# A change to a kernel

A Trainium2 kernel in Tile. Each change is traced through the code before it is run; then its result is given, and at the end why.

## The inputs

From the reference program:

~~~python
D_MODEL = 1024
BATCH = 1
SEQ = 1024
DEPTH = 1
HEAD_DIM = 64
ROPE_THETA = 10000.0
NORM_EPS = 1e-6
NEG_INF = -1e30
FORCE_SCORE = 1e9
DIFF_HEADS = 4
DIFF_VDIM = 2 * HEAD_DIM
DIFF_Q_BLOCK = 128
NSA_HEADS = 8
NSA_KV_GROUPS = 2
NSA_HPG = NSA_HEADS // NSA_KV_GROUPS
CMP_LEN = 32
CMP_STRIDE = 16
CMP_HIDDEN = 4 * HEAD_DIM
SEL_LEN = 64
SEL_TOPK = 16
WINDOW = 512
NSA_Q_BLOCK = 64
D_FF = int(math.ceil(8 * D_MODEL / 3 / 256)) * 256
DIFF_QK = DIFF_HEADS * 2 * HEAD_DIM
DIFF_V = DIFF_HEADS * DIFF_VDIM
NSA_Q = NSA_HEADS * HEAD_DIM
NSA_KV = NSA_KV_GROUPS * HEAD_DIM
NSA_GATES = 3 * NSA_HEADS
MERGE_GATES = 2 * D_MODEL
IN_SPLITS = (DIFF_QK, DIFF_QK, DIFF_V, NSA_Q, NSA_KV, NSA_KV, NSA_KV, NSA_KV, NSA_KV, NSA_KV, NSA_GATES, MERGE_GATES)
IN_DIM = sum(IN_SPLITS)
A_WIDTH = DIFF_V
B_WIDTH = NSA_HEADS * HEAD_DIM
kernel_name = "hybrid_diffattn_nsa_block"
_drawn_inputs = setup_inputs
def setup_inputs(seed: int = 0) -> dict:
    key = jax.random.key(seed)
    ks = jax.random.split(key, 22)
    def nrm(k, shape, scale):
        return jax.random.normal(k, shape, jnp.float32) * scale
    return {
        "x": nrm(ks[0], (BATCH, SEQ, D_MODEL), 1.0),
        "positions": jnp.tile(jnp.arange(SEQ, dtype=jnp.int32)[None, :], (BATCH, 1)),
        "attn_norm_g": 1.0 + nrm(ks[1], (DEPTH, D_MODEL), 0.02),
        "w_in": nrm(ks[2], (DEPTH, D_MODEL, IN_DIM), D_MODEL ** -0.5),
        "diff_lambda": nrm(ks[3], (DEPTH, 4, HEAD_DIM), 0.1),
        "diff_subln_g": 1.0 + nrm(ks[4], (DEPTH, DIFF_VDIM), 0.02),
        "cmp_pe_k": nrm(ks[5], (DEPTH, CMP_LEN, HEAD_DIM), 0.1),
        "cmp_pe_v": nrm(ks[6], (DEPTH, CMP_LEN, HEAD_DIM), 0.1),
        "cmp_k_w1": nrm(ks[7], (DEPTH, CMP_LEN * HEAD_DIM, CMP_HIDDEN), (CMP_LEN * HEAD_DIM) ** -0.5),
        "cmp_k_w2": nrm(ks[8], (DEPTH, CMP_HIDDEN, HEAD_DIM), CMP_HIDDEN ** -0.5),
        "cmp_v_w1": nrm(ks[9], (DEPTH, CMP_LEN * HEAD_DIM, CMP_HIDDEN), (CMP_LEN * HEAD_DIM) ** -0.5),
        "cmp_v_w2": nrm(ks[10], (DEPTH, CMP_HIDDEN, HEAD_DIM), CMP_HIDDEN ** -0.5),
        "w_branch_a": nrm(ks[11], (DEPTH, A_WIDTH, D_MODEL), A_WIDTH ** -0.5),
        "w_branch_b": nrm(ks[12], (DEPTH, B_WIDTH, D_MODEL), B_WIDTH ** -0.5),
        "w_out": nrm(ks[13], (DEPTH, D_MODEL, D_MODEL), D_MODEL ** -0.5),
        "ffn_norm_g": 1.0 + nrm(ks[14], (DEPTH, D_MODEL), 0.02),
        "w_gate": nrm(ks[15], (DEPTH, D_MODEL, D_FF), D_MODEL ** -0.5),
        "w_up": nrm(ks[16], (DEPTH, D_MODEL, D_FF), D_MODEL ** -0.5),
        "w_down": nrm(ks[17], (DEPTH, D_FF, D_MODEL), D_FF ** -0.5),
        "final_norm_g": 1.0 + nrm(ks[18], (D_MODEL,), 0.02),
    }
def setup_inputs(seed=0):
    import zlib
    import numpy as np
    out = dict(_drawn_inputs(seed))
    spreads = {}
    factors = {'attn_norm_g': 3.133,
     'diff_lambda': 8.0,
     'diff_subln_g': 6.299,
     'cmp_pe_k': 8.0,
     'cmp_pe_v': 3.65,
     'cmp_k_w1': 2.866,
     'cmp_k_w2': 2.907,
     'ffn_norm_g': 4.174,
     'final_norm_g': 2.9}
    for name, (base, spread) in spreads.items():
        noise = np.random.default_rng([zlib.crc32(name.encode()), seed]).standard_normal(out[name].shape)
        drawn = base * np.exp(spread * noise) if base else spread * noise
        out[name] = jnp.asarray(drawn.astype(out[name].dtype))
    for name, factor in factors.items():
        out[name] = (out[name] * factor).astype(out[name].dtype)
    return out
~~~

## The kernel

This version passes the check below. Parts that the changes do not touch are left out, as marked.

~~~python
import math
from contextlib import ExitStack
import concourse.bass as bass
import concourse.tile as tile
from concourse import mybir
from concourse._compat import with_exitstack
F32 = mybir.dt.float32
R = mybir.dt.float32r
I32 = mybir.dt.int32
BF = mybir.dt.bfloat16
AF = mybir.ActivationFunctionType
OP = mybir.AluOpType
AX = mybir.AxisListType.X
PSUM = bass.MemoryType.PSUM
S = 1024
OPTB = lambda br, j: False
SCA = lambda br, j: False
JORD = (3, 0, 2, 1)
MGF = lambda n, N: N * ((n + 1) / N) ** 1.0
TK = dict(schedule_with_timeline_sim=True)
D = 1024
NT = S // 128
KD = D // 128
HD = 64
DH = 4
NH = 8
NC = 63
DFF = 2816
NF = DFF // 128
EPS = 1e-6
BIG = 1e30
LAM_INIT = 0.8 - 0.6 * math.exp(-0.3 * 0)
QSCALE = -(HD ** -0.5)
COL_DQ, COL_DK, COL_DV, COL_NQ = 0, 512, 1024, 1536
COL_KC, COL_KS, COL_GATE, COL_MG = 2048, 2304, 2816, 2840
INV_FREQ = [1.0, 0.7498942017555237, 0.5623413324356079, 0.4216965138912201, 0.3162277638912201,
# ... lines 37 to 43 left out
def pieces(value, bits, n):
    out, rest = [], value
    for _ in range(n):
        e = math.floor(math.log2(rest)) - bits + 1
        p = math.floor(rest / 2.0 ** e) * 2.0 ** e
        out.append(p)
        rest -= p
    return out
def bcast_rows(ap, n, extra=()):
    return bass.AP(tensor=ap.tensor, offset=ap.offset, ap=[[0, 128], [1, n]])
@with_exitstack
def hybrid_block(ctx: ExitStack, tc: tile.TileContext, x, positions, attn_norm_g, w_in, diff_lambda,
                 diff_subln_g, cmp_pe_k, cmp_pe_v, cmp_k_w1, cmp_k_w2, cmp_v_w1, cmp_v_w2, w_branch_a,
                 w_branch_b, w_out, ffn_norm_g, w_gate, w_up, w_down, final_norm_g, out):
    nc = tc.nc
    V, A, G, T = nc.vector, nc.scalar, nc.gpsimd, nc.tensor
    x, out = x[0], out[0]
    w_in, w_branch_a, w_branch_b, w_out = w_in[0], w_branch_a[0], w_branch_b[0], w_out[0]
    w_gate, w_up, w_down = w_gate[0], w_up[0], w_down[0]
    mg_dram = [tc.dram_tile((128, S), F32, name="mgd%d" % i) for i in range(2 * KD)]
    ya_dram = [tc.dram_tile((128, S), F32, name="yad%d" % i) for i in range(DH)]
    def pool(name, bufs=1, **kw):
        return tc.tile_pool(name=name, bufs=bufs, reuse_waits="tile", **kw)
    const = ctx.enter_context(pool("const"))
    ident = const.tile([128, 128], F32, name="ident")
    G.memset(ident, 0.0)
    G.affine_select(ident, ident, pattern=[[-1, 128]], compare_op=OP.not_equal, fill=1.0, base=0,
                    channel_multiplier=1)
    causal = const.tile([128, 128], F32, name="causal")
    winmask = const.tile([128, 128], F32, name="winmask")
    G.memset(causal, 0.0)
    G.affine_select(causal, causal, pattern=[[-1, 128]], compare_op=OP.is_ge, fill=BIG, base=0,
                    channel_multiplier=1)
    G.memset(winmask, 0.0)
    G.affine_select(winmask, winmask, pattern=[[1, 128]], compare_op=OP.is_gt, fill=BIG, base=0,
                    channel_multiplier=-1)
    epst = const.tile([128, 1], F32, name="epst")
    V.memset(epst, EPS)
    identb = const.tile([128, 128], BF, name="identb")
    causalb = const.tile([128, 128], BF, name="causalb")
    winb = const.tile([128, 128], BF, name="winb")
    G.tensor_copy(identb, ident)
    G.tensor_copy(causalb, causal)
    G.tensor_copy(winb, winmask)
    def mm3(ps, pairs):
        n = len(pairs)
        for i, ((ah, al), (bh, bl)) in enumerate(pairs):
            T.matmul(ps, ah, bh, start=(i == 0), stop=False)
            T.matmul(ps, ah, bl, start=False, stop=False)
            last = T.matmul(ps, al, bh, start=False, stop=(i == n - 1))
        return last
    def rsqrt(pool, shape, ss, scale, name):
        a = pool.tile(shape, F32, name=name + "_a", bufs=2)
        r = pool.tile(shape, F32, name=name + "_r", bufs=2)
        t = pool.tile(shape, F32, name=name + "_t", bufs=2)
        A.activation(t, ss, AF.Sqrt, scale=scale, bias=epst)
        V.tensor_scalar(a, ss, scale, EPS, op0=OP.mult, op1=OP.add)
# ... lines 101 to 109 left out
    def norm_transpose(pool, psum, ptag, srcs, gain, dst_h, dst_l, tcol, eng=G, ubufs=2, ss=None):
        n = len(srcs)
        known = ss is not None
        if not known:
            ss = pool.tile([128, 2], F32, name="ss", bufs=2)[:, :n]
        sq = pool.tile([128, D], F32, name="sq", bufs=1) if eng is G else None
        us = [pool.tile([128, D], F32, name="u", bufs=ubufs) for _ in srcs]
        for i, src in enumerate(srcs):
            if eng is G:
                G.tensor_mul(us[i], src, gain)
            if not known:
                A.activation(sq if eng is G else us[i], src, AF.Square, accum_out=ss[:, i:i + 1])
        r = rsqrt(pool, [128, n], ss, 1.0 / D, "nrm%d" % n)
        for i, (src, u) in enumerate(zip(srcs, us)):
# ... lines 124 to 126 left out
            else:
                V.scalar_tensor_tensor(u, src, ri, gain, op0=OP.mult, op1=OP.mult)
            tp = psum.tile([128, KD, 128], F32, name=ptag, bufs=2)
            for k in range(KD):
                T.transpose(tp[:, k, :], u[:, k * 128:(k + 1) * 128], ident)
            hs = dst_h[:, :, tcol:tcol + 128]
            A.activation(hs, tp, AF.Copy)
            V.tensor_sub(dst_l[:, :, tcol:tcol + 128], tp, hs)
            tcol += 128
    att = ctx.enter_context(ExitStack())
    pst = att.enter_context(ExitStack())
    psum = pst.enter_context(pool("psumd", space=PSUM))
    early = ExitStack()
    ac = early.enter_context(pool("ac"))
    uh = ac.tile([128, KD, S], R, name="uh")
    ul = ac.tile([128, KD, S], R, name="ul")
    ropeC = ac.tile([128, NT, 2, HD], F32, name="ropeC")
    ropeS = ac.tile([128, NT, 2, HD], F32, name="ropeS")
    nlam = ac.tile([128, 1], F32, name="nlam")
    gsub = ac.tile([128, 128], F32, name="gsub")
    work = early.enter_context(pool("work", bufs=2))
    pcfg = {"tr": 1, "mm": 1}
    pst_last = [None]
    def tr_tile():
        return psum.tile([128, 4, 128], F32, name="tr", bufs=pcfg["tr"])
    def mm_tile(n):
        t = psum.tile([128, 512], F32, name="mm", bufs=pcfg["mm"])
        return t[:, :n]
    def s_tile():
        return psum.tile([128, 1024], F32, name="s", bufs=2)
    def chunks(w):
        return [(c, min(512, w - c)) for c in range(0, w, 512)]
    def load_weights(wp, parts, cap, rawbufs=1):
        width = sum(n for _, n in parts)
        whs, wls = [], []
        for k0 in range(0, KD, 2):
            if k0 % 4 == 0:
                raw = wp.tile([128, 4, cap], F32, name="pw_raw", bufs=rawbufs)[:, :, :width]
                c = 0
                for c0, n in parts:
                    nc.sync.dma_start(raw[:, :, c:c + n], w_in[k0 * 128:(k0 + 4) * 128, c0:c0 + n].rearrange(
                        "(k p) n -> p k n", p=128))
                    c += n
            rk = raw[:, k0 % 4:k0 % 4 + 2]
            wh = wp.tile([128, 2, cap], R, name="pw_h%d" % k0)[:, :, :width]
            wl = wp.tile([128, 2, cap], R, name="pw_l%d" % k0)[:, :, :width]
            V.tensor_copy(wh, rk)
            V.tensor_sub(wl, rk, wh)
            whs += [wh[:, 0], wh[:, 1]]
            wls += [wl[:, 0], wl[:, 1]]
        return whs, wls
    def project(w, tb, n):
        ps = mm_tile(n)
        ts = slice(tb * 128, (tb + 1) * 128)
        pst_last[0] = mm3(ps, [((uh[:, k, ts], ul[:, k, ts]), (w[0][k], w[1][k])) for k in range(KD)])
        return ps
    def rope_parts(ps, shape, C, Sn):
        n = math.prod(shape)
        v1 = work.tile([128, 256], F32, name="t1")[:, :n]
        v2 = work.tile([128, 256], F32, name="t2")[:, :n]
        if len(shape) == 3:
            v1, v2, pv = [v.rearrange("p (a b c) -> p a b c", a=shape[0], b=shape[1]) for v in (v1, v2, ps)]
        else:
            v1, v2, pv = [v.rearrange("p (a c) -> p a c", a=shape[0]) for v in (v1, v2, ps)]
        V.tensor_mul(v1, pv, C)
        V.tensor_mul(v2[..., 0:32], pv[..., 32:64], Sn[..., 0:32])
        V.tensor_mul(v2[..., 32:64], pv[..., 0:32], Sn[..., 32:64])
        return v1, v2
    def split_pair(dst, src, eng=V):
        hi = dst[..., 0, :]
        eng.tensor_copy(hi.bitcast(R), src)
        eng.tensor_sub(dst[..., 1, :], src, hi)
    def flat(ap):
        return ap.rearrange("p a b -> p (a b)")
    dwx = ExitStack()
    dw = dwx.enter_context(pool("dw"))
    def head_weights(h):
        return load_weights(dw, [(COL_DQ + h * 128, 128), (COL_DK + h * 128, 128), (COL_DV + h * 128, 128)], 384,
                            rawbufs=2)
    with pool("setup", side="right") as sp:
        posi = sp.tile([128, NT], I32, name="posi")
        nc.scalar.dma_start(posi, positions[0].rearrange("(t p) -> p t", p=128))
        xts = [sp.tile([128, D], F32, name="xt", bufs=4)]
        nc.sync.dma_start(xts[0], x[0:128, :])
        gB = sp.tile([128, D], F32, name="gB")
        nc.scalar.dma_start(gB, bcast_rows(attn_norm_g[0], D))
        warm = sp.tile([128, 1], F32, name="warm")
        V.memset(warm, 1.0)
        A.activation(warm, warm, AF.Sqrt)
        inv = sp.tile([128, 32], F32, name="inv")
        for i, f in enumerate(INV_FREQ):
            G.memset(inv[:, i:i + 1], f)
        pos = sp.tile([128, NT], F32, name="pos")
        V.tensor_copy(pos, posi)
        sh = [128, NT, 32]
        ang = sp.tile(sh, F32, name="ang")
        kk = sp.tile(sh, F32, name="kk")
        kb = sp.tile(sh, F32, name="kb")
        magic = 1.5 * 2.0 ** 23
        def cycles(dst, src):
            V.tensor_scalar(dst, src, 1.0 / (2.0 * math.pi), magic, op0=OP.mult, op1=OP.add)
            V.tensor_scalar(dst, dst, magic, None, op0=OP.subtract)
        def rope_angles():
# ... lines 230 to 251 left out
        for tbs in ((0,), (1,), (2, 3), (4, 5), (6, 7)):
            for tb in tbs:
                if tb > 0:
                    xts.append(sp.tile([128, D], F32, name="xt", bufs=4))
                    nc.sync.dma_start(xts[tb], x[tb * 128:(tb + 1) * 128, :])
            if tbs[0] == 1:
                w0 = head_weights(0)
            norm_transpose(sp, psum, "s", [xts[tb] for tb in tbs], gB, uh, ul, tbs[0] * 128,
                           V if tbs[0] < 2 else G, ubufs=3)
            if tbs[0] == 1:
                rope_angles()
    with pool("da", bufs=2) as da, pool("mgp") as mgp:
        st = {}
        def d_project(n):
            h, i = divmod(n, NT)
            if i == 0:
                st["w"] = w0 if h == 0 else head_weights(h)
                st["kT", h] = da.tile([128, 2, S], R, name="kT")
                st["vv", h] = da.tile([128, NT, 2, 128], R, name="vv")
# ... lines 271 to 274 left out
            t1, t2 = rope_parts(ps[:, :256], (2, 2, HD), ropeC[:, i, :, None, :].to_broadcast(shp),
                                ropeS[:, i, :, None, :].to_broadcast(shp))
            A.activation(vv[:, i, 0], ps[:, 256:384], AF.Copy)
            V.tensor_sub(vv[:, i, 1], ps[:, 256:384], vv[:, i, 0])
            qd = da.tile([128, 2, 2, HD], F32, name="qd")
            for d_ in range(2):
                G.tensor_add(qd[:, :, d_], t1[:, 0], t2[:, 0])
            kf = da.tile([128, 2, HD], F32, name="kf")
            G.tensor_add(kf, t1[:, 1], t2[:, 1])
            ks = da.tile([128, 2, 2, HD], F32, name="ks")
            split_pair(ks, kf, G)
            st["qk", n] = (qd, ks)
        def d_transpose(n):
# ... lines 288 to 293 left out
            qh = da.tile([128, 2, 128], R, name="qh")
            ql = da.tile([128, 2, 128], R, name="ql")
# ... lines 296 to 299 left out
        def d_scores(n):
            h, i = divmod(n, NT)
            W = (i + 1) * 128
            qh, ql = st.pop(("q", n))
            kT = st["kT", h]
            mn = da.tile([128, 2], F32, name="mn")
            sm = da.tile([128, 2], F32, name="sm")
            rc = da.tile([128, 2], F32, name="rc")
            p0 = da.tile([128, S], F32, name="p0")[:, :W]
# ... lines 309 to 325 left out
        def d_values(n):
            h, i = divmod(n, NT)
            p0 = st.pop(("p", n))
            if i == 0:
                st["y", h] = (da.tile([128, NT, 128], F32, name="yraw"), da.tile([128, NT], F32, name="yss"))
            yraw, yss = st["y", h]
            o = psum.tile([128, 256], F32, name="o", bufs=1)
            parts = []
            for b0 in range(0, i + 1, 4):
# ... lines 335 to 338 left out
                ah = da.tile([128, 4, 128], R, name="ah")
                al = da.tile([128, 4, 128], R, name="al")
# ... lines 341 to 348 left out
            ot = da.tile([128, 128], F32, name="ot")
# ... lines 350 to 352 left out
        def d_norm(h):
            yraw, yss = st.pop(("y", h))
            rs = rsqrt(da, [128, NT], yss, 1.0 / 128, "sub")
            V.tensor_scalar(rs, rs, 1.0 - LAM_INIT, None, op0=OP.mult)
            for i in range(NT):
                V.scalar_tensor_tensor(yraw[:, i], yraw[:, i], rs[:, i:i + 1], gsub, op0=OP.mult, op1=OP.mult)
            nc.gpsimd.dma_start(ya_dram[h], flat(yraw))
        def lam_scalar():
            lam = da.tile([128, 4, HD], F32, name="lam", bufs=1)
            nc.gpsimd.dma_start(flat(lam), bcast_rows(diff_lambda[0], 4 * HD))
            nc.gpsimd.dma_start(gsub, bcast_rows(diff_subln_g[0], 128))
            lp = da.tile([128, 2, HD], F32, name="lp", bufs=1)
            ls = da.tile([128, 2], F32, name="ls", bufs=1)
            V.tensor_mul(lp, lam[:, 0:4:2, :], lam[:, 1:4:2, :])
            V.tensor_reduce(ls, lp, op=OP.add, axis=AX)
            A.activation(ls, ls, AF.Exp)
            V.tensor_sub(nlam, ls[:, 1:2], ls[:, 0:1])
            V.tensor_scalar(nlam, nlam, -LAM_INIT, None, op0=OP.add)
        def merge_unit(u):
            blk, half = divmod(u, 2)
            if half == 0:
                raw = mgp.tile([128, KD, 128], F32, name="mg_raw")
                wh = mgp.tile([128, KD, 128], R, name="mg_h", bufs=2)
                wl = mgp.tile([128, KD, 128], R, name="mg_l", bufs=2)
                c0 = COL_MG + blk * 128
                nc.sync.dma_start(raw, w_in[:, c0:c0 + 128].rearrange("(k p) n -> p k n", p=128))
                V.tensor_copy(wh, raw)
                V.tensor_sub(wl, raw, wh)
                st["mg"] = (wh, wl)
            wh, wl = st["mg"]
            hs = slice(half * 512, half * 512 + 512)
            with tc.issue_after(st["last"].ins):
                ps = psum.tile([128, 512], F32, name="mg", bufs=1)
                mm3(ps, [((wh[:, k], wl[:, k]), (uh[:, k, hs], ul[:, k, hs])) for k in range(KD)])
            mst = mgp.tile([128, 512], F32, name="mg_st", bufs=2)
            A.activation(mst, ps, AF.Copy)
            nc.gpsimd.dma_start(mg_dram[blk][:, hs], mst)
        N = DH * NT
        mg_done = [0]
        def mg_target(n):
            return int(MGF(n, N) + 1e-6)
        for n in range(-2, N):
# ... lines 395 to 404 left out
            if n >= 0:
                while mg_done[0] < mg_target(n):
                    merge_unit(mg_done[0])
                    mg_done[0] += 1
                if n >= NT and n % NT == 0:
                    d_norm(n // NT - 1)
        d_norm(DH - 1)
    dwx.close()
    pst.close()
    pst = att.enter_context(ExitStack())
    psum = pst.enter_context(pool("psumk", space=PSUM))
    pcfg.update(tr=3, mm=5)
    nks = att.enter_context(pool("nks", side="right"))
    gates = nks.tile([128, NT, 24], F32, name="gates")
    kC = nks.tile([128, 2, 2, HD], R, name="kC")
    vC = nks.tile([128, 2, 2, 128], R, name="vC")
    cmask = nks.tile([128, NT, HD], BF, name="cmask")
    nka = att.enter_context(pool("nka", side="right"))
    kNs, vNs = [], []
    def kv_tiles(pl, j):
        vNs.append(pl.tile([128, NT, 2, 2, HD], R, name="vN%d" % j))
        kNs.append(pl.tile([128, 2, 2, S], R, name="kN%d" % j))
# ... lines 427 to 432 left out
    pe = cp.tile([128, 2, 2, HD], F32, name="pe")
    for j, src in enumerate((cmp_pe_k, cmp_pe_v)):
        for var in range(2):
            nc.gpsimd.dma_start(pe[:, j, var, :], bass.AP(
                tensor=src.tensor, offset=src.offset + var * 16 * HD, ap=[[0, 8], [HD, 16], [1, HD]]))
    cm32 = cp.tile([128, NT, HD], F32, name="cm32")
    G.memset(cm32, 0.0)
    G.affine_select(cm32, cm32, pattern=[[128, NT], [-16, HD]], compare_op=OP.is_ge, fill=BIG, base=-31,
                    channel_multiplier=1)
    G.tensor_copy(cmask, cm32)
    xC = cp.tile([128, 2, 2, 2, 2, S // 2], R, name="xC")
    def pipelined(first, second, items, lag=1):
        buf = []
        for it in items:
            buf.append((it, first(it)))
            if len(buf) > lag:
                second(*buf.pop(0))
        for b in buf:
            second(*b)
    kst = {}
    def k_project(it):
# ... lines 454 to 458 left out
        ps = project(kst["w"], tb, 280 if kind == "c" else 256)
        sh = [128, 2, HD]
        if kind == "q":
# ... lines 462 to 464 left out
            qf = work2.tile([128, 4, HD], F32, name="xf")
            G.tensor_add(qf, t1, t2)
            qs = work2.tile([128, 4, 2, HD], F32, name="xs", bufs=4)
# ... lines 468 to 472 left out
        if kind == "kv":
            kd = work2.tile([128, 2, 2, HD], F32, name="xc")
            for d_ in range(2):
                G.tensor_add(kd[:, :, d_], t1, t2)
            vN = vNs[j]
            A.activation(vN[:, tb, :, 0], pv, AF.Copy)
            V.tensor_sub(vN[:, tb, :, 1], pv, vN[:, tb, :, 0])
            return kd
        A.activation(gates[:, tb], ps[:, 256:280], AF.Copy)
        xc = work2.tile([128, 2, 2, HD], F32, name="xc")
        G.tensor_add(xc[:, 0], t1, t2)
        A.activation(xc[:, 1], pv, AF.Copy)
        out_ = []
        for jj in range(2):
            xs = work2.tile([128, 2, 2, 2, HD], F32, name="xs", bufs=4)
# ... lines 488 to 494 left out
    def k_transpose(it, data):
        kind, j, tb = it
        ts = slice(tb * 128, (tb + 1) * 128)
        if kind == "q":
            tp = tr_tile()
            for b in range(4):
                T.transpose(tp[:, b], flat(data[:, b]), ident)
            A.activation(qN[:, j * 4:j * 4 + 4, ts], tp, AF.Copy)
        elif kind == "kv":
            tp = tr_tile()
            for g in range(2):
                T.transpose(tp[:, g], flat(data[:, g]), ident)
            kN = kNs[j]
            A.activation(kN[:, 0, :, ts], tp[:, 0:2], AF.Copy)
            V.tensor_sub(kN[:, 1, :, ts], tp[:, 0:2], kN[:, 0, :, ts])
        else:
            for jj in range(2):
                tp = tr_tile()
                for g in range(2):
                    for var in range(2):
                        T.transpose(tp[:, g * 2 + var], flat(data[jj][:, g, var]), ident)
                hs_ = slice(tb * 64, tb * 64 + 64)
                for par in range(2):
                    rows = slice(par * 64, par * 64 + 64)
                    hi = xC[rows, 0, jj, :, :, hs_].rearrange("p v g t -> p g v t")
                    src = tp[rows, :, par::2].rearrange("p (g v) t -> p g v t", g=2)
                    A.activation(hi, src, AF.Copy)
                    V.tensor_sub(xC[rows, 1, jj, :, :, hs_].rearrange("p v g t -> p g v t"), src, hi)
    pipelined(k_project, k_transpose, [("c", 0, tb) for tb in range(NT)] + [("kv", 0, tb) for tb in range(NT)])
    for j, (w1, w2) in enumerate(((cmp_k_w1, cmp_k_w2), (cmp_v_w1, cmp_v_w2))):
        hc = mm_tile(256)[:127]
        w1v = w1[0].rearrange("(m p) n -> p m n", p=128)
        w2s = cp.tile([128, 2, 2, HD], F32, name="w2s")
        for r in range(2):
            nc.gpsimd.dma_start(w2s[:, :, r], w2[0].rearrange("(f p) n -> p f n", p=128))
        for mc in range(0, 16, 4):
            raw = cp.tile([128, 4, 256], F32, name="w1_raw", bufs=2)
            wh = cp.tile([128, 4, 256], R, name="w1_h", bufs=2)
            wl = cp.tile([128, 4, 256], R, name="w1_l", bufs=2)
            nc.sync.dma_start(raw, w1v[:, mc:mc + 4, :])
            A.activation(wh, raw, AF.Copy)
            V.tensor_sub(wl, raw, wh)
            for b in range(4):
                m = mc + b
                sv = [flat(xC[:, v, j, m // 8])[:, m % 8 + (m // 8) * 8:m % 8 + (m // 8) * 8 + 8 * 126 + 1:8]
                      for v in range(2)]
                T.matmul(hc, sv[0], wh[:, b], start=(m == 0), stop=False)
                T.matmul(hc, sv[0], wl[:, b], start=False, stop=False)
                T.matmul(hc, sv[1], wh[:, b], start=False, stop=(m == 15))
        hs = cp.tile([128, 256], F32, name="hs")
        A.activation(hs[:127], hc, AF.Silu)
        hT = cp.tile([128, 2, 128], F32, name="hT")
        tp = tr_tile()
        for f in range(2):
            T.transpose(tp[:, f, :127], hs[:127, f * 128:(f + 1) * 128], ident[:127, :127])
        V.memset(hT, 0.0)
        V.tensor_copy(hT[:, :, 0:63], tp[:, 0:2, 0:63])
# ... lines 552 to 559 left out
        else:
            V.memset(vC.bitcast(F32), 0.0)
            hd = cp.tile([128, 2, 2, HD], F32, name="hd")
            for g in range(2):
# ... lines 564 to 568 left out
                for par in range(2):
                    rows = slice(par * 64, par * 64 + 64)
                    V.tensor_copy(vC[rows, g, par, 0:64], vp[rows])
                    V.tensor_sub(vC[rows, g, par, 64:128], vp[rows], vC[rows, g, par, 0:64])
    cpx.close()
    nkb = att.enter_context(pool("nkb", side="right"))
    kv_tiles(nkb, 1)
    qN = nkb.tile([128, NH, S], R, name="qN")
    pipelined(k_project, k_transpose, [("kv", 1, tb) for tb in range(NT)] +
              [("q", hq, tb) for hq in range(2) for tb in range(NT)])
    A.activation(gates, gates, AF.Sigmoid)
    early.close()
    pst.close()
    psum = att.enter_context(pool("psumn", space=PSUM))
    pcfg.update(tr=3, mm=1)
    ybp = ctx.enter_context(ExitStack())
    ybT = ybp.enter_context(pool("yb")).tile([128, NH // 2, S], F32, name="ybT")
    yap = ybp.enter_context(pool("ya"))
    ya = [yap.tile([128, DH, S], R, name="ya%d" % i) for i in range(2)]
    def ya_transpose(h):
        yr = yap.tile([128, NT, 128], F32, name="yr")
        nc.sync.dma_start(flat(yr), ya_dram[h])
        for i0 in (0, 4):
            tp = tr_tile()
            for b in range(4):
                T.transpose(tp[:, b], yr[:, i0 + b], ident)
            dst = [y[:, h, i0 * 128:i0 * 128 + 512] for y in ya]
            A.activation(dst[0], flat(tp), AF.Copy)
            V.tensor_sub(dst[1], flat(tp), dst[0])
    with pool("na", bufs=2) as na:
        nst = {}
        sh8 = [128, NH, HD]
        def n_cmp(j):
            for a in range(2):
                i = 2 * j + a
                ts = slice(i * 128, (i + 1) * 128)
                cs = s_tile()[:, :512]
                T.matmul(cs, identb, cmask[:, i:i + 1, :].to_broadcast(sh8), start=True, stop=False)
                for h in range(NH):
                    for v in range(2):
                        T.matmul(cs[:, h * 64:h * 64 + 64], qN[:, h, ts], kC[:, v, h // 4], start=False,
                                 stop=(h == NH - 1 and v == 1))
                cs = cs.rearrange("p (a b) -> p a b", a=NH)
                pc = na.tile(sh8, F32, name="pc", bufs=8)
                cst = na.tile([128, NH], F32, name="cst")
                V.tensor_reduce(cst, cs, op=OP.min, axis=AX)
                V.tensor_sub(pc, cs, cst[:, :, None].to_broadcast(sh8))
                A.activation(pc, pc, AF.Exp, scale=-1.0)
                V.tensor_reduce(cst, pc, op=OP.add, axis=AX)
                V.reciprocal(cst, cst)
                V.tensor_mul(cst, cst, gates[:, i, 0:8])
                if i == 0:
                    G.affine_select(cst, cst, pattern=[[0, NH]], compare_op=OP.is_ge, fill=0.0, base=-31,
                                    channel_multiplier=1)
                G.tensor_mul(pc, pc, cst[:, :, None].to_broadcast(sh8))
                nst["pc", j, a] = pc
        def n_scores(u):
            j, h, br = u
            g = h // 4
            pb = []
            sm = na.tile([128, 2], F32, name="sm", bufs=4)
            for a in range(2):
                i = 2 * j + a
                k0 = 0 if br == 0 else max(0, i - 4)
                W = (i + 1 - k0) * 128
                s_ = s_tile()
                qv = qN[:, h, i * 128:(i + 1) * 128]
                for c0, n in chunks(W):
                    for v in range(2):
                        if v == 1:
                            if c0 + n == W:
                                T.matmul(s_[:, W - 128:W], identb, causalb, start=False, stop=False)
                            if c0 == 0 and br == 1 and i >= 4:
                                T.matmul(s_[:, 0:128], identb, winb, start=False, stop=False)
                        T.matmul(s_[:, c0:c0 + n], qv, kNs[br][:, v, g, k0 * 128 + c0:k0 * 128 + c0 + n],
                                 start=(v == 0), stop=(v == 1))
                mn = na.tile([128, 1], F32, name="mn", bufs=4)
                V.tensor_reduce(mn, s_[:, :W], op=OP.min, axis=AX)
                p = na.tile([128, S if br == 0 else 640], F32, name="p%d" % br, bufs=3)[:, :W]
                A.activation(p, s_[:, :W], AF.Exp, bias=mn, scale=-1.0, accum_out=sm[:, a:a + 1])
                pb.append((p, k0))
            V.reciprocal(sm, sm)
            V.tensor_mul(sm, sm, gates[:, 2 * j:2 * j + 2, (br + 1) * 8 + h])
            for a in range(2):
                p = pb[a][0]
                if SCA(br, j):
                    A.activation(p, p, AF.Copy, scale=sm[:, a:a + 1])
                else:
                    G.tensor_mul(p, p, sm[:, a:a + 1].to_broadcast([128, p.shape[1]]))
            nst["p", u] = pb
        def n_values(u):
            j, h, br = u
            g = h // 4
            i0, i1 = 2 * j, 2 * j + 1
            pb = nst.pop(("p", u))
            if br == 0:
                total = 2 * (1 + (i1 + 1) + (i1 - max(0, i0 - 4) + 1))
                nst["o"] = [mm_tile(256), 0, total]
                if h % 2 == 0:
                    tp = tr_tile()
                    for a in range(2):
                        T.transpose(tp[:, a], flat(nst["pc", j, a][:, h:h + 2]), ident)
                    ch = na.tile([128, 2, 128], R, name="ch")
                    cl = na.tile([128, 2, 128], R, name="cl")
                    A.activation(ch, tp[:, 0:2], AF.Copy)
                    V.tensor_sub(cl, tp[:, 0:2], ch)
                    nst["c"] = (ch, cl)
            ost = nst["o"]
            def av(lhsT, rhs, q0, q1):
                o, done, total = ost
                T.matmul(o[:, q0:q1], lhsT, rhs, start=(done == 0), stop=(done == total - 1))
                ost[1] += 1
            def flush():
                if "todo" in nst:
                    nst.pop("todo")()
            def after_cmp(h=h, g=g, c=nst["c"]):
                for t in c:
                    av(vC[:, g, h % 2], flat(t), 0, 256)
            for b0 in range(pb[0][1], i1 + 1, 4):
                nb = min(4, i1 + 1 - b0)
                ph = na.tile([128, 4, 2, 128], R, name="ph", bufs=2)
                pl = na.tile([128, 4, 2, 128], R, name="pl", bufs=2)
                for a, i in enumerate((i0, i1)):
# ... lines 692 to 696 left out
                    for b in bs:
                        T.transpose(tp[:, b - b0], p[:, (b - k0) * 128:(b - k0 + 1) * 128], ident)
                    sl = slice(bs[0] - b0, bs[-1] - b0 + 1)
                    if OPTB(br, j):
                        pf = na.tile([128, 4, 128], F32, name="pf", bufs=3)
                        A.activation(pf[:, sl], tp[:, sl], AF.Copy)
                        V.tensor_copy(ph[:, sl, a], pf[:, sl])
                        G.tensor_sub(pl[:, sl, a], pf[:, sl], ph[:, sl, a])
                    else:
                        A.activation(ph[:, sl, a], tp[:, sl], AF.Copy)
                        V.tensor_sub(pl[:, sl, a], tp[:, sl], ph[:, sl, a])
                flush()
                if br == 0 and b0 == 0:
                    after_cmp()
                def go(b0=b0, nb=nb, ph=ph, pl=pl):
                    for b in range(b0, b0 + nb):
                        q0 = 0 if b <= i0 else 128
                        q1 = 256 if b >= pb[1][1] else 128
                        for pt in (ph, pl):
                            av(flat(vNs[br][:, b, g]), flat(pt[:, b - b0])[:, q0:q1], q0, q1)
                nst["todo"] = go
            if br == 1:
                def fin(o=ost[0], go=nst["todo"]):
                    go()
                    assert ost[1] == ost[2]
                    r0 = (h % 2) * 64
                    ot = na.tile([64, 256], F32, name="ot")
                    A.activation(ot, o[64:128], AF.Copy)
                    V.tensor_add(ybT[r0:r0 + 64, h // 2, i0 * 128:i0 * 128 + 256], o[0:64], ot)
                nst["todo"] = fin
        blocks = [(hp, j) for hp in range(NH // 2) for j in JORD]
        units = [(j, 2 * hp + e, br) for hp, j in blocks for e in range(2) for br in range(2)]
        n_cmp(JORD[0])
        n_scores(units[0])
        for n, u in enumerate(units):
            if n + 1 < len(units):
                n_scores(units[n + 1])
            n_values(u)
            blk, r = divmod(n, 4)
            if r == 1 and blk + 1 < len(JORD):
                nst.pop("todo")()
                n_cmp(JORD[blk + 1])
            if r == 1 and blk in (5, 7, 9, 11):
                ya_transpose((blk - 5) // 2)
        if "todo" in nst:
            nst.pop("todo")()
    att.close()
    mres = ctx.enter_context(ExitStack())
    mT = mres.enter_context(pool("mT", side="right")).tile([128, 2, KD, S], R, name="mT")
    wop = mres.enter_context(pool("wo", side="right"))
    NW = 256
    def load_wo(ch):
        whs, wls = [], []
        for k0 in range(0, KD, 2):
            if k0 % 4 == 0:
                raw = wop.tile([128, 4, NW], F32, name="wo_raw")
                nc.sync.dma_start(raw, w_out[k0 * 128:(k0 + 4) * 128, ch * NW:(ch + 1) * NW].rearrange(
                    "(k p) n -> p k n", p=128))
            rk = raw[:, k0 % 4:k0 % 4 + 2]
            wh = wop.tile([128, 2, NW], R, name="wo_h%d" % k0)
            wl = wop.tile([128, 2, NW], R, name="wo_l%d" % k0)
            V.tensor_copy(wh, rk)
            V.tensor_sub(wl, rk, wh)
            whs += [wh[:, 0], wh[:, 1]]
            wls += [wl[:, 0], wl[:, 1]]
        return whs, wls
    def load_ffn_weights(pl, nm, src, f, bufs):
        raw = pl.tile([128, KD, 128], F32, name=nm + "r", bufs=1)
        nc.sync.dma_start(raw, src[:, f * 128:(f + 1) * 128].rearrange("(k p) n -> p k n", p=128))
        wh = pl.tile([128, KD, 128], R, name=nm + "h", bufs=bufs)
        wl = pl.tile([128, KD, 128], R, name=nm + "l", bufs=bufs)
        V.tensor_copy(wh, raw)
        V.tensor_sub(wl, raw, wh)
        return wh, wl
    with pool("br") as br, pool("brp", space=PSUM) as bp:
        yb = [br.tile([128, NH // 2, S], R, name="yb%d" % i) for i in range(2)]
        for hp in range(NH // 2):
            V.tensor_copy(yb[0][:, hp], ybT[:, hp])
            V.tensor_sub(yb[1][:, hp], ybT[:, hp], yb[0][:, hp])
        for dm in range(KD):
            ws = []
            for nm, src in (("wa", w_branch_a), ("wb", w_branch_b)):
                raw = br.tile([128, 4, 128], F32, name=nm + "_r", bufs=1)
                nc.sync.dma_start(raw, src[:, dm * 128:(dm + 1) * 128].rearrange("(k p) n -> p k n", p=128))
                wh = br.tile([128, 4, 128], R, name=nm + "_h", bufs=2)
                wl = br.tile([128, 4, 128], R, name=nm + "_l", bufs=2)
                V.tensor_copy(wh, raw)
                V.tensor_sub(wl, raw, wh)
                ws.append((wh, wl))
            sg = br.tile([128, 2, S], F32, name="sg", bufs=2)
            for b in range(2):
                nc.sync.dma_start(sg[:, b], mg_dram[b * KD + dm])
            A.activation(sg, sg, AF.Sigmoid)
            for half in range(2):
                hs = slice(half * 512, half * 512 + 512)
                for b, yy in enumerate((ya, yb)):
                    ps = bp.tile([128, 512], F32, name="br", bufs=4)
                    mm3(ps, [((ws[b][0][:, k], ws[b][1][:, k]), (yy[0][:, k, hs], yy[1][:, k, hs]))
                             for k in range(4)])
                    V.tensor_mul(sg[:, b, hs], sg[:, b, hs], ps)
                V.tensor_add(sg[:, 0, hs], sg[:, 0, hs], sg[:, 1, hs])
                V.tensor_copy(mT[:, 0, dm, hs], sg[:, 0, hs])
                V.tensor_sub(mT[:, 1, dm, hs], sg[:, 0, hs], mT[:, 0, dm, hs])
        wo = load_wo(0)
    ybp.close()
    hres = ctx.enter_context(pool("hres"))
    hx = hres.tile([128, NT, D], F32, name="hx")
    u2 = hres.tile([128, 2, KD, S], R, name="u2")
    ff0 = ctx.enter_context(pool("ff0"))
    wg0 = load_ffn_weights(ff0, "w0", w_gate, 0, 1)
    with pool("op") as op, pool("opp", space=PSUM) as pp:
        gF = op.tile([128, D], F32, name="gF")
        nc.sync.dma_start(gF, bcast_rows(ffn_norm_g[0], D))
        for tb in range(NT):
            nc.sync.dma_start(hx[:, tb], x[tb * 128:(tb + 1) * 128, :])
        junk = op.tile([128, NW], F32, name="junk")
        ssp = op.tile([128, NT, D // NW], F32, name="ssp")
        sst = op.tile([128, NT], F32, name="sst")
        for ch in range(D // NW):
            if ch > 0:
                wo = load_wo(ch)
            for tb in range(NT):
                ts = slice(tb * 128, (tb + 1) * 128)
                ps = pp.tile([128, 512], F32, name="wo", bufs=4)[:, :NW]
                mm3(ps, [((mT[:, 0, k, ts], mT[:, 1, k, ts]), (wo[0][k], wo[1][k])) for k in range(KD)])
                hsl = hx[:, tb, ch * NW:(ch + 1) * NW]
                V.tensor_add(hsl, hsl, ps)
# ... lines 824 to 829 left out
    with pool("ff") as ff, pool("ffp", space=PSUM) as fp:
        gO = ff.tile([128, D], F32, name="gO")
        nc.sync.dma_start(gO, bcast_rows(final_norm_g, D))
        def gate_up(f):
            cs = slice(f * 128, (f + 1) * 128)
            ws = []
            ws.append(wg0 if f == 0 else load_ffn_weights(ff, "wg", w_gate, f, 2))
            ws.append(load_ffn_weights(ff, "wu", w_up, f, 2))
            raw = ff.tile([128, D], F32, name="wdr", bufs=1)
            nc.sync.dma_start(raw, w_down[cs, :])
            dh = ff.tile([128, D], R, name="wdh", bufs=2)
            dl = ff.tile([128, D], R, name="wdl", bufs=2)
            V.tensor_copy(dh, raw)
            V.tensor_sub(dl, raw, dh)
            hh = ff.tile([128, S], R, name="hh", bufs=2)
            hl = ff.tile([128, S], R, name="hl", bufs=2)
            for half in range(2):
                hs = slice(half * 512, half * 512 + 512)
                pgu = []
                for b in range(2):
                    ps = fp.tile([128, 512], F32, name="gu%d" % b, bufs=2)
                    wh, wl = ws[b]
                    mm3(ps, [((wh[:, k], wl[:, k]), (u2[:, 0, k, hs], u2[:, 1, k, hs])) for k in range(KD)])
                    pgu.append(ps)
                sl = ff.tile([128, 512], F32, name="sl", bufs=2)
                A.activation(sl, pgu[0], AF.Silu)
                V.tensor_mul(sl, sl, pgu[1])
                V.tensor_copy(hh[:, hs], sl)
                V.tensor_sub(hl[:, hs], sl, hh[:, hs])
            return hh, hl, dh, dl
        def down(sts, last):
            for tb in range(NT):
                ts = slice(tb * 128, (tb + 1) * 128)
                for c in range(2):
                    cs = slice(c * 512, c * 512 + 512)
                    ps = fp.tile([128, 512], F32, name="dn", bufs=4)
                    mm3(ps, [((hh[:, ts], hl[:, ts]), (dh[:, cs], dl[:, cs])) for hh, hl, dh, dl in sts])
                    V.tensor_add(hx[:, tb, cs], hx[:, tb, cs], ps)
                if last:
                    sq = ff.tile([128, D], F32, name="sq", bufs=1)
                    y = ff.tile([128, D], F32, name="y", bufs=2)
                    ss = ff.tile([128, 1], F32, name="ss", bufs=2)
                    A.activation(sq, hx[:, tb], AF.Square, accum_out=ss)
                    r = rsqrt(ff, [128, 1], ss, 1.0 / D, "fin")
                    if tb in (0, 2, 4):
                        G.tensor_mul(y, hx[:, tb], gO)
                        A.activation(y, y, AF.Copy, scale=r)
                    else:
                        V.scalar_tensor_tensor(y, hx[:, tb], r, gO, op0=OP.mult, op1=OP.mult)
                    nc.sync.dma_start(out[ts, :], y)
        sts = []
        for f in range(NF):
# ... lines 882 to 885 left out
_INS = ["x", "positions", "attn_norm_g", "w_in", "diff_lambda", "diff_subln_g", "cmp_pe_k", "cmp_pe_v",
        "cmp_k_w1", "cmp_k_w2", "cmp_v_w1", "cmp_v_w2", "w_branch_a", "w_branch_b", "w_out", "ffn_norm_g",
        "w_gate", "w_up", "w_down", "final_norm_g"]
def kernel(**inputs):
# ... lines 890 to 894 left out
    for name in _INS:
        a = np.ascontiguousarray(inputs[name])
        arrays[f"in_{name}_dram"] = a
        args.append(nc.dram_tensor(f"in_{name}_dram", a.shape, mybir.dt.from_np(a.dtype),
                                   kind="ExternalInput").ap())
    args.append(nc.dram_tensor("out_0_dram", (1, S, D), F32, kind="ExternalOutput").ap())
# ... lines 901 to 905 left out
~~~

## The check

Each version is built for the chip and then run in the instruction-level simulator with its race detector on. The run must end, and the outputs must be finite and agree with the reference within bounds. A version can fail by a data race, a semaphore race, a deadlock, NaN or inf, wrong values, a read of memory that it has not written, or a refusal by the build. The simulator fills memory that was never written with NaN and refuses most reads of bytes that still belong to an earlier tile. Tile gives a tile its slot at its first write; tiles of one tag take their slots in the order in which the code first writes them, while other ready work may be reordered; a deadlock over slots is found when the kernel is built. The race detector takes semaphore waits and drains, with what follows from them, as order. Queue order serves between TensorE's matmuls and transposes, except in the row-tile case below; on another engine it does not order a compute instruction's write after an earlier compute instruction's read, whatever the distance. It also counts as data races, when nothing orders them, two engines on one PSUM bank and 32-partition quadrant, reads included; two matmuls from different row tiles of one tiling mode into one bank and quadrant; and two Pool instructions in which different Q7 cores both read or both write the same 16 partitions, the cores being counted from each operand's start partition. A wait on an engine's compute instruction covers its earlier compute instructions. Most reads of SBUF or PSUM bytes last written under another tensor's name are refused, padding included.

## Change 1, to the kernel above

~~~diff
--- before.py
+++ after.py
@@ -61,6 +61,7 @@
     w_in, w_branch_a, w_branch_b, w_out = w_in[0], w_branch_a[0], w_branch_b[0], w_out[0]
     w_gate, w_up, w_down = w_gate[0], w_up[0], w_down[0]
     mg_dram = [tc.dram_tile((128, S), F32, name="mgd%d" % i) for i in range(2 * KD)]
+    ba_dram = [tc.dram_tile((128, S), F32, name="bad%d" % i) for i in range(KD)]
     ya_dram = [tc.dram_tile((128, S), F32, name="yad%d" % i) for i in range(DH)]
     def pool(name, bufs=1, **kw):
         return tc.tile_pool(name=name, bufs=bufs, reuse_waits="tile", **kw)
@@ -580,7 +581,7 @@
     early.close()
     pst.close()
     psum = att.enter_context(pool("psumn", space=PSUM))
-    pcfg.update(tr=3, mm=1)
+    pcfg.update(tr=2, mm=1)
     ybp = ctx.enter_context(ExitStack())
     ybT = ybp.enter_context(pool("yb")).tile([128, NH // 2, S], F32, name="ybT")
     yap = ybp.enter_context(pool("ya"))
@@ -596,6 +597,23 @@
             A.activation(dst[0], flat(tp), AF.Copy)
             V.tensor_sub(dst[1], flat(tp), dst[0])
     with pool("na", bufs=2) as na:
+        def branch_a(u):
+            dm, half = divmod(u, 2)
+            if half == 0:
+                raw = na.tile([128, DH, 128], F32, name="wa_r", bufs=1)
+                wh = na.tile([128, DH, 128], R, name="wa_h", bufs=2)
+                wl = na.tile([128, DH, 128], R, name="wa_l", bufs=2)
+                nc.sync.dma_start(raw, w_branch_a[:, dm * 128:(dm + 1) * 128].rearrange("(k p) n -> p k n", p=128))
+                V.tensor_copy(wh, raw)
+                V.tensor_sub(wl, raw, wh)
+                nst["wa"] = (wh, wl)
+            wh, wl = nst["wa"]
+            hs = slice(half * 512, half * 512 + 512)
+            ps = psum.tile([128, 512], F32, name="bat", bufs=1)
+            mm3(ps, [((wh[:, k], wl[:, k]), (ya[0][:, k, hs], ya[1][:, k, hs])) for k in range(DH)])
+            bst = na.tile([128, 512], F32, name="ba_st", bufs=1)
+            A.activation(bst, ps, AF.Copy)
+            nc.gpsimd.dma_start(ba_dram[dm][:, hs], bst)
         nst = {}
         sh8 = [128, NH, HD]
         def n_cmp(j):
@@ -609,7 +627,7 @@
                         T.matmul(cs[:, h * 64:h * 64 + 64], qN[:, h, ts], kC[:, v, h // 4], start=False,
                                  stop=(h == NH - 1 and v == 1))
                 cs = cs.rearrange("p (a b) -> p a b", a=NH)
-                pc = na.tile(sh8, F32, name="pc", bufs=8)
+                pc = na.tile(sh8, F32, name="pc", bufs=2)
                 cst = na.tile([128, NH], F32, name="cst")
                 V.tensor_reduce(cst, cs, op=OP.min, axis=AX)
                 V.tensor_sub(pc, cs, cst[:, :, None].to_broadcast(sh8))
@@ -724,20 +742,22 @@
                     A.activation(ot, o[64:128], AF.Copy)
                     V.tensor_add(ybT[r0:r0 + 64, h // 2, i0 * 128:i0 * 128 + 256], o[0:64], ot)
                 nst["todo"] = fin
-        blocks = [(hp, j) for hp in range(NH // 2) for j in JORD]
+        blocks = [(hp, j) for j in range(NT // 2) for hp in range(NH // 2)]
         units = [(j, 2 * hp + e, br) for hp, j in blocks for e in range(2) for br in range(2)]
-        n_cmp(JORD[0])
+        n_cmp(0)
         n_scores(units[0])
         for n, u in enumerate(units):
             if n + 1 < len(units):
                 n_scores(units[n + 1])
             n_values(u)
             blk, r = divmod(n, 4)
-            if r == 1 and blk + 1 < len(JORD):
+            if r == 1 and blk % 4 == 3 and blk < 12:
                 nst.pop("todo")()
-                n_cmp(JORD[blk + 1])
-            if r == 1 and blk in (5, 7, 9, 11):
-                ya_transpose((blk - 5) // 2)
+                n_cmp(blk // 4 + 1)
+            if n < 8 and n % 2 == 1:
+                ya_transpose(n // 2)
+            if r == 3:
+                branch_a(blk)
         if "todo" in nst:
             nst.pop("todo")()
     att.close()
@@ -775,7 +795,7 @@
             V.tensor_sub(yb[1][:, hp], ybT[:, hp], yb[0][:, hp])
         for dm in range(KD):
             ws = []
-            for nm, src in (("wa", w_branch_a), ("wb", w_branch_b)):
+            for nm, src in (("wb", w_branch_b),):
                 raw = br.tile([128, 4, 128], F32, name=nm + "_r", bufs=1)
                 nc.sync.dma_start(raw, src[:, dm * 128:(dm + 1) * 128].rearrange("(k p) n -> p k n", p=128))
                 wh = br.tile([128, 4, 128], R, name=nm + "_h", bufs=2)
@@ -786,12 +806,15 @@
             sg = br.tile([128, 2, S], F32, name="sg", bufs=2)
             for b in range(2):
                 nc.sync.dma_start(sg[:, b], mg_dram[b * KD + dm])
+            bat = br.tile([128, S], F32, name="bat", bufs=2)
+            nc.sync.dma_start(bat, ba_dram[dm])
             A.activation(sg, sg, AF.Sigmoid)
+            G.tensor_mul(sg[:, 0], sg[:, 0], bat)
             for half in range(2):
                 hs = slice(half * 512, half * 512 + 512)
-                for b, yy in enumerate((ya, yb)):
+                for b, yy in ((1, yb),):
                     ps = bp.tile([128, 512], F32, name="br", bufs=4)
-                    mm3(ps, [((ws[b][0][:, k], ws[b][1][:, k]), (yy[0][:, k, hs], yy[1][:, k, hs]))
+                    mm3(ps, [((ws[0][0][:, k], ws[0][1][:, k]), (yy[0][:, k, hs], yy[1][:, k, hs]))
                              for k in range(4)])
                     V.tensor_mul(sg[:, b, hs], sg[:, b, hs], ps)
                 V.tensor_add(sg[:, 0, hs], sg[:, 0, hs], sg[:, 1, hs])
~~~

### Trace

1. The hunks, in order.
 - `ba_dram`: eight DRAM tiles of (128, 1024) F32.
 - `pcfg.update(tr=2, mm=1)`: tag `tr` in pool `psumn` goes from three slots to two.
 - `branch_a(u)`: new tags `wa_r`, `wa_h`, `wa_l`, `ba_st` in `na` and PSUM tag `bat`; it reads `ya`, `w_branch_a` and writes `ba_dram`.
 - Tag `pc` goes from bufs=8 to bufs=2.
 - `blocks` now has j as the outer loop and hp as the inner one; the triggers of `n_cmp` and `ya_transpose` move, and `branch_a(blk)` runs at r == 3.
 - In the `br` phase the `wa` weights go, `bat` is loaded from `ba_dram`, `G.tensor_mul` applies it, and only branch b multiplies on TensorE.

2. PSUM space of `psumn`. A `tr` tile is 4*128*4 = 2048 bytes, one bank, so two slots take 2 banks. `mm` takes 1. An `s` tile is 4096 bytes, so two slots take 4 banks. `bat` takes 1. The sum is 2+1+4+1 = 8, the Trainium skill's bank count for PSUM. Before, it was 3+1+4 = 8. The space fits.

3. SBUF space of `na`. `pc` is 512 F32 = 2 KiB per slot, so six slots fewer free 12 KiB. The new tags take 2 (`wa_r`) + 4 (`wa_h`) + 4 (`wa_l`) + 2 (`ba_st`) = 12 KiB. The net is zero. In pool `br`, the removed `wa` tags free 2+4+4 = 10 KiB while `bat` adds 8 KiB, so that pool shrinks.

4. Do two `pc` slots suffice? `n_cmp(j)` writes two tiles, a = 0 and 1. Their readers are the transposes under `if br == 0:` and `if h % 2 == 0:`, which is r == 0 of each block. For j = 0 the blocks are blk 0..3, and the last read is at n = 12 (blk 3, h = 6). `n_cmp(1)` is traced at n = 13 (`r == 1 and blk % 4 == 3`), after that read. The middle trip has last read n = 28 and `n_cmp(2)` at n = 29; the last has n = 44 and `n_cmp(3)` at n = 45. blk 15 fails `blk < 12`. Each key `("pc", j, a)` exists before blk 4j begins, and no slot is wanted back before its reader is traced.

5. `nst.pop("todo")()` at n = 13: the unit has br == 1, so `nst["todo"] = fin` has just been set, and the pop succeeds. At n = 14 `flush()` finds no key and passes. The next `mm_tile(256)` gets its slot at its first write in `after_cmp`, traced after `fin` has read `o`. With mm=1 this order does not close a circle.

6. Does a cut to two `tr` slots make a wait cycle? In the printed `ya_transpose`, `n_values` (its c part) and the transposes, each tile is written by TensorE and then read by ScalarE and VectorE before the next is asked for. The ch/cl tile needs one slot, then is drained. Lines 692 to 696, which would show the `tp` of the inner loop, are left out; the printed uses after them drain `tp` within the same pass over a.

7. `nst` inside `branch_a` is defined after the function but before the first call, so the name resolves. `wh, wl` are written at half == 0 and kept in `nst["wa"]` for half == 1. Both operands of `mm3` are float32r, the output is 512 F32 in one bank, and the copy out is ScalarE from PSUM; the DMA source is SBUF. These are legal.

8. Who writes `ya` before `branch_a` reads it? The read is `(ya[0][:, k, hs], ya[1][:, k, hs])) for k in range(DH)`, so it takes k = 0, 1, 2, 3. The only writer is `ya_transpose(h)`, through `dst = [y[:, h, i0 * 128:i0 * 128 + 512] for y in ya]`, which fills one head h. The trigger is `if n < 8 and n % 2 == 1: ya_transpose(n // 2)`:
 - n = 1 writes head 0.
 - n = 3 writes head 1.
 - n = 5 writes head 2.
 - n = 7 writes head 3.
 The trigger of the reader is `if r == 3: branch_a(blk)`. Its first trip is n = 3, blk = 0, u = 0, dm = 0, half = 0, hs = 0:512.

9. At n = 3 in code order, `ya_transpose(1)` runs first, then `branch_a(0)`. Heads 0 and 1 are written in columns 0:512. Heads 2 and 3 are not written until n = 5 and n = 7. Does some dependency make the matmul wait for them? The writers are traced later, so Tile sees a write after a read: it holds `ya_transpose(2)` behind the matmuls of `branch_a(0)`, the wrong way round for this purpose. No earlier memset of `ya` is printed; its `yap.tile([128, DH, S], R, ...)` line only names it. The slot exists, since head 0 was written at n = 1, so the read is not of an unplaced tile.

10. What do those bytes hold? `ybp` is opened after `early.close()`, so `ya` may lie where earlier tiles of `ac` or `work` were, or in bytes never written. Either way, nothing was written there under the name `ya0` or `ya1` for k = 2, 3. The simulator refuses a read of either; the latter hold its NaN fill.

11. Later trips. `branch_a(1)` at n = 7 comes after `ya_transpose(3)` in the same iteration, so all four heads are there. A middle trip, u = 8 at n = 35, and the last, u = 15 at n = 63, read full data. Only u = 0 is early, and it feeds `ba_dram[0][:, 0:512]`.

12. The remaining phase. `ba_dram[dm]` gets both halves from u = 2dm and 2dm+1, covering dm 0..7, and the sync DMA that loads `bat` reads a Tile DRAM tile written by the gpsimd queue, the same form as `mg_dram`. The Trainium skill says only the completion semaphore orders two DMAs; Tile sets that wait from the tracked tile. `G.tensor_mul(sg[:, 0], sg[:, 0], bat)` has SBUF operands only, legal for GpSimd, and each core stays on its own 16 partitions. `ws[0]` is now the b weights, and `sg[:, 1]` is multiplied by their product. The arithmetic there is right.

13. Weighing. Space, slots, pops, `pc` and the final phase hold. One fault is certain on every schedule: `branch_a(0)` reads heads 2 and 3 of `ya` before their writer is even traced. It would be met as a read of unwritten or foreign bytes at the matmul, before any output could be NaN or wrong. The forecast is failure by such a read.

Verdict before the run: it reads memory that it has not written, or goes out of bounds (chance of passing: 3 in 100).

### Result

The version read memory that it had not written, or went out of bounds.

~~~text
RuntimeError: Attempt to read data for sbuf tensor ya0_6887 (id: 943) accessed memory that's potentially conflicting with
  - uh_117 (line 142, id: 13)
~~~

## Trying a fix

Steps 8 to 10 found it. `ya0_6887` (id 943) is `ya[0]`, read by `branch_a(0)` at n = 3 before heads 2 and 3 are written; those bytes still belong to `uh_117` (line 142, id 13). All four `ya_transpose` calls must precede that read.

~~~diff
--- before.py
+++ after.py
@@ -755,6 +755,6 @@
                 nst.pop("todo")()
                 n_cmp(blk // 4 + 1)
-            if n < 8 and n % 2 == 1:
-                ya_transpose(n // 2)
+            if n < DH:
+                ya_transpose(n)
             if r == 3:
                 branch_a(blk)
~~~

Heads 0 to 3 are now transposed at n = 0, 1, 2 and 3, and the last call stands before `branch_a(0)`, so every `branch_a` trip reads written columns. Tags, slot counts and space totals stay the same. The four transposes now come closer together on one `yr` slot and two `tr` slots, but each tile is drained before the next. A fault in the later phases, not reached before, is the remaining risk. Chance of passing: 87 in 100.

The patched version passed the check.

The run confirms that with all four heads transposed by n = 3 the read is served; the patched version was not run on a chip. The patch cures the fault, keeps all sixteen `branch_a` units where the change put them, and gives up only the spacing of the transposes over n = 1 to 7. The forecast's "each tile is drained before the next" holds for code order: with two `tr` slots a second tile may be filled while the first is read.

## Why change 1 failed

Tile orders a read only behind writers traced before it; a writer traced later is held behind the read. Before the change, `ya_transpose` ran at n = 21, 29, 37 and 45, and the only reader of `ya` outside `ya_transpose` was the `br` phase, traced after the whole unit loop. On a chip, by the code's order, unit 0 would multiply stale data of the earlier tile into `ba_dram[0][:, 0:512]` and so into the output (not run).

The trace in hindsight. The forecast was right, and steps 8 and 9 decided it by listing the head written at n = 1, 3, 5 and 7 against the reader's first trip at n = 3. Step 10 left two cases open, an earlier tile's bytes or bytes never written; for `ya[0]` the message settles it as the first. Step 6 rested partly on left-out lines of `n_values` and said so. The patched version leaves `tr=2`, `pc` at two slots and the final phase as the change made them, and it passed, so those conclusions stand in the simulator.

To carry over. When a change moves a consumer into a loop that also fills its operand piecewise, list at the consumer's first trip which pieces the program has already traced as written, since a writer traced later is ordered after the read.
